# A change to a kernel

A Trainium2 kernel in Tile. Each change is traced through the code before it is run; then its result is given, and at the end why.

## The inputs

From the reference program:

~~~python
D_MODEL = 1024
BATCH = 1
SEQ = 1024
DEPTH = 2
HEAD_DIM = 64
M_HEADS = 4
M_DIM = 64
CONV_WIDTH = 4
CHUNK = 128
S_HEADS = 8
S_KV_HEADS = 2
WINDOW = 128
D_HEADS = 4
D_QK = 32
D_V = 64
Q_BLOCK = 128
ROPE_THETA = 10000.0
D_FF = 4 * D_MODEL
EPS = 1e-6
M_WIDTH = M_HEADS * M_DIM
S_WIDTH = S_HEADS * HEAD_DIM
S_KV_WIDTH = S_KV_HEADS * HEAD_DIM
D_QK_WIDTH = D_HEADS * 2 * D_QK
D_WIDTH = D_HEADS * D_V
MIX_WIDTH = M_WIDTH + S_WIDTH + D_WIDTH
SPLIT_SIZES = (M_WIDTH, M_WIDTH, M_WIDTH, M_WIDTH, M_HEADS, M_HEADS,
               S_WIDTH, S_KV_WIDTH, S_KV_WIDTH,
               D_QK_WIDTH, D_QK_WIDTH, D_WIDTH)
IN_WIDTH = sum(SPLIT_SIZES)
kernel_name = 'hybrid_mlstm_swa_diffattn_block'
_drawn_inputs = setup_inputs
def setup_inputs(seed: int = 0) -> dict:
    key = jax.random.key(seed)
    ks = jax.random.split(key, 21)
    f32 = jnp.float32
    def nrm(k, shape, scale):
        return jax.random.normal(k, shape, f32) * scale
    def gain(k, shape):
        return 1.0 + 0.02 * jax.random.normal(k, shape, f32)
    return {
        'x': jax.random.normal(ks[0], (BATCH, SEQ, D_MODEL), f32),
        'w_in': nrm(ks[1], (DEPTH, D_MODEL, IN_WIDTH), D_MODEL ** -0.5),
        'conv_w': nrm(ks[2], (DEPTH, CONV_WIDTH, 2 * M_WIDTH), CONV_WIDTH ** -0.5),
        'conv_b': nrm(ks[3], (DEPTH, 2 * M_WIDTH), 0.01),
        'i_bias': nrm(ks[4], (DEPTH, M_HEADS), 0.1),
        'f_bias': 3.0 + nrm(ks[5], (DEPTH, M_HEADS), 0.5),
        'm_norm_g': gain(ks[6], (DEPTH, M_WIDTH)),
        'sinks': nrm(ks[7], (DEPTH, S_HEADS), 0.5),
        'lam_q1': nrm(ks[8], (DEPTH, D_QK), 0.1),
        'lam_k1': nrm(ks[9], (DEPTH, D_QK), 0.1),
        'lam_q2': nrm(ks[10], (DEPTH, D_QK), 0.1),
        'lam_k2': nrm(ks[11], (DEPTH, D_QK), 0.1),
        'sub_g': gain(ks[12], (DEPTH, D_V)),
        'w_out': nrm(ks[13], (DEPTH, MIX_WIDTH, D_MODEL), MIX_WIDTH ** -0.5),
        'w_up': nrm(ks[14], (DEPTH, D_MODEL, D_FF), D_MODEL ** -0.5),
        'w_down': nrm(ks[15], (DEPTH, D_FF, D_MODEL), D_FF ** -0.5),
        'g_pre_mix': gain(ks[16], (DEPTH, D_MODEL)),
        'g_post_mix': gain(ks[17], (DEPTH, D_MODEL)),
        'g_pre_mlp': gain(ks[18], (DEPTH, D_MODEL)),
        'g_post_mlp': gain(ks[19], (DEPTH, D_MODEL)),
    }
def setup_inputs(seed=0):
    import zlib
    import numpy as np
    out = dict(_drawn_inputs(seed))
    spreads = {}
    factors = {'conv_b': 8.0,
     'i_bias': 64.0,
     'm_norm_g': 15.801,
     'sinks': 34.022,
     'sub_g': 13.056,
     'g_post_mix': 2.798,
     'g_pre_mlp': 3.265,
     'g_post_mlp': 3.481}
    for name, (base, spread) in spreads.items():
        noise = np.random.default_rng([zlib.crc32(name.encode()), seed]).standard_normal(out[name].shape)
        drawn = base * np.exp(spread * noise) if base else spread * noise
        out[name] = __import__('jax').numpy.asarray(drawn.astype(out[name].dtype))
    for name, factor in factors.items():
        out[name] = (out[name] * factor).astype(out[name].dtype)
    return out
~~~

## The kernel

This version passes the check below. Parts that the changes do not touch are left out, as marked.

~~~python
import math
from contextlib import ExitStack, nullcontext
import numpy as np
import concourse.bass as bass
import concourse.tile as tile
from concourse import mybir
from concourse._compat import with_exitstack
F32 = mybir.dt.float32
F32R = mybir.dt.float32r
BF16 = mybir.dt.bfloat16
AF = mybir.ActivationFunctionType
ALU = mybir.AluOpType
AX = mybir.AxisListType
P = 128
T = 1024
DM = 1024
DFF = 4096
DEPTH = 2
EPS = 1e-6
NEG = -1e30
POS = 1e30
NT = T // P
EARLY = 100000
PB_IB, PB_FB, PB_SINK, PB_MG, PB_SUBG, PB_LAM = 0, 4, 8, 16, 272, 336
PB_W = 464
@with_exitstack
def hybrid_kernel(ctx: ExitStack, tc: tile.TileContext, x_in, w_t, w_g, w_v, w_out, w_up, w_down,
                  pb, cv, gains, g_mlp, rope_t, masks, out):
    nc = tc.nc
    PSUM = bass.MemoryType.PSUM
    tc.cur_priority = 100000
    cst = ctx.enter_context(tc.tile_pool(name="cst", bufs=1))
    sm = ctx.enter_context(tc.tile_pool(name="sm", bufs=1))
    st = ctx.enter_context(tc.tile_pool(name="st", bufs=3))
    st8 = ctx.enter_context(tc.tile_pool(name="st8", bufs=5))
    pools = {}
    def pool(tag, bufs, space=None):
        kw = {} if space is None else {"space": space}
        pools[tag] = ctx.enter_context(tc.tile_pool(name="p_" + tag, bufs=bufs, **kw))
    pool("big", 6)
    pool("whl", 2)
    pool("wd", 4)
    pool("ws", 4)
    pool("e", 4)
    pool("at", 2)
    pool("pt", 2)
    pool("ev", 6)
    pool("raw", 2)
    pool("od", 3)
    pool("ys", 1)
    pool("mo", 1)
    pool("yy", 2)
    pool("mm", 2, PSUM)
    pool("ad", 2, PSUM)
    pool("as", 2, PSUM)
    pool("pvd", 1, PSUM)
    pool("pvs", 1, PSUM)
    dr = ctx.enter_context(tc.tile_pool(name="dr", bufs=2, space=bass.MemoryType.DRAM))
    nc.scalar.preload_act_table_set("natural_log_exp_and_others")
    def new(tag, shape, name, dt=F32):
        return pools[tag].tile(list(shape), dt, name=name, tag=tag)
    def BIG(name, dt=F32R):
        return new("big", (P, 4096), name, dt)
    def BIG3(name, dt=F32R):
        return BIG(name, dt).rearrange("p (t c) -> p t c", t=4)
    def EV(name, dt=F32, shape=(P, 512)):
        return new("ev", shape, name, dt)
    def PS(tag, name):
        return new(tag, (P, 512), name)
    def ahead(n):
        return tc.high_priority(offset=n) if n else nullcontext()
    def split(hi, lo, src):
        nc.scalar.copy(hi, src)
        nc.vector.tensor_sub(lo, src, hi.bitcast(F32))
    def load_split(hi, lo, src):
        raw = lo.bitcast(F32)
        nc.sync.dma_start(raw, src)
        nc.scalar.copy(hi, raw)
        nc.vector.tensor_sub(lo, raw, hi.bitcast(F32))
    def load_w(hi, lo, src, step, gain=None):
        for c in range(0, hi.shape[1], step):
            with ahead(1000):
                r = new("raw", (P, step), "rw")
                nc.sync.dma_start(r, src[:, c:c + step])
            with ahead(1000):
                if gain is None:
                    split(hi[:, c:c + step], lo[:, c:c + step], r)
                    continue
                for j in range(step // P):
                    cs, rj, g = slice(c + j * P, c + j * P + P), r[:, j * P:j * P + P], gain[:, c // P + j:c // P + j + 1]
                    nc.scalar.activation(hi[:, cs], rj, AF.Copy, scale=g)
                    nc.vector.scalar_tensor_tensor(out=lo[:, cs], in0=rj, scalar=g, in1=hi[:, cs].bitcast(F32),
                                                   op0=ALU.mult, op1=ALU.subtract)
    x_tiles = {}
    def load_x(t):
        with ahead(5000):
            x_tiles[t] = new("e", (P, DM), "xt")
            nc.sync.dma_start(x_tiles[t], x_in[t * P:(t + 1) * P, :])
    load_x(0)
    mk = cst.tile([P, 5 * P], F32, name="mk")
    with ahead(5000):
        nc.sync.dma_start(mk[:, 0:P], masks[:, 0:P])
    nc.sync.dma_start(mk[:, P:5 * P], masks[:, P:5 * P])
    ident = mk[:, 0:P]
    tri_u = mk[:, P:2 * P]
    sel_l = mk[:, 2 * P:3 * P]
    jj = mk[:, 3 * P:4 * P]
    m_st = mk[:, 4 * P:5 * P]
    mdif = cst.tile([P, 512], F32, name="mdif")
    nc.vector.memset(mdif[:, 0:384], 0.0)
    nc.sync.dma_start(mdif[:, 384:512], masks[:, 6 * P:7 * P])
    m_swa = cst.tile([P, 2 * P], F32, name="m_swa")
    nc.sync.dma_start(m_swa, masks[:, 5 * P:7 * P])
    m_cur = m_swa[:, P:2 * P]
    mhalf = cst.tile([P, 8], F32, name="mhalf")
    nc.vector.memset(mhalf, -0.5)
    def rstd_of(ss, n, eps=EPS):
        rs = st.tile([P, n], F32, name="rs", tag="rs")
        nc.gpsimd.tensor_scalar(rs, ss, eps, None, ALU.add)
        nc.gpsimd.tensor_tensor(out=rs, in0=rs, in1=mhalf[:, 0:n], op=ALU.pow)
        return rs
    def rstd_row(src):
        junk = EV("junk", BF16, (P, 1024))
        ss = st.tile([P, 1], F32, name="ss", tag="ss")
        nc.scalar.activation(junk, src, AF.Square, scale=1.0 / 32.0, accum_out=ss)
        return rstd_of(ss, 1)
    def pre_norm_transpose(src, g, h, hT, lT, t):
        rs = rstd_row(src)
        if g is None:
            nc.scalar.activation(h, src, AF.Copy, scale=rs)
        else:
            scale_gain(h, src, rs, g)
        transpose_split(h, hT, lT, t)
    def transpose_split(h, hT, lT, t):
        for b in range(2):
            tr = PS("as", "tr")
            for j in range(4):
                k = b * 4 + j
                nc.tensor.transpose(tr[:, j * P:(j + 1) * P], h[:, k * P:(k + 1) * P], ident)
            split(hT[:, t, b * 512:(b + 1) * 512], lT[:, t, b * 512:(b + 1) * 512], tr)
    def load_gain(dst, l, j):
        nc.scalar.dma_start(dst, gains[l, j:j + 1, :].partition_broadcast(P))
    def load_gain_halves(l, j):
        gs = []
        for hf in range(2):
            g = EV("gh")
            nc.scalar.dma_start(g, gains[l, j:j + 1, hf * 512:(hf + 1) * 512].partition_broadcast(P))
            gs.append(g)
        return gs
    def scale_gain(out, src, rs, g):
        if not isinstance(g, list):
            nc.vector.scalar_tensor_tensor(out=out, in0=src, scalar=rs, in1=g, op0=ALU.mult, op1=ALU.mult)
            return
        for hf in range(2):
            hs = slice(hf * 512, (hf + 1) * 512)
            nc.vector.scalar_tensor_tensor(out=out[:, hs], in0=src[:, hs], scalar=rs, in1=g[hf], op0=ALU.mult, op1=ALU.mult)
    hT = [BIG3(f"hT{i}") for i in range(2)]
    lT = [BIG3(f"lT{i}") for i in range(2)]
# ... lines 159 to 169 left out
    def first_norm(t):
        if t not in x_tiles:
            load_x(t)
        pre_norm_transpose(x_tiles[t], g0, x_tiles[t], hT[t // 4], lT[t // 4], t % 4)
    first_norm(0)
    x_cur = x_in
    for l in range(DEPTH):
        lam_init = 0.8 - 0.6 * math.exp(-0.3 * l)
        last_layer = l == DEPTH - 1
        pbt = sm.tile([P, PB_W], F32, name="pbt")
        nc.scalar.dma_start(pbt, pb[l:l + 1, :].partition_broadcast(P))
        cvt = sm.tile([P, 4, 5], F32, name="cvt")
        nc.scalar.dma_start(cvt, cv[l])
        lamp = EV("lamp", F32, (P, 2, 32))
        nc.vector.tensor_mul(lamp, pbt[:, PB_LAM:PB_LAM + 64].rearrange("p (a b) -> p a b", a=2),
                             pbt[:, PB_LAM + 64:PB_LAM + 128].rearrange("p (a b) -> p a b", a=2))
        lams = sm.tile([P, 2], F32, name="lams")
        nc.vector.tensor_reduce(out=lams, in_=lamp, axis=AX.X, op=ALU.add)
        lame = sm.tile([P, 2], F32, name="lame")
        nc.scalar.activation(lame, lams, AF.Exp)
        nlam = sm.tile([P, 1], F32, name="nlam")
        nc.vector.tensor_sub(nlam, lame[:, 1:2], lame[:, 0:1])
        nc.vector.tensor_scalar(nlam, nlam, -lam_init, None, ALU.add)
        nsk = sm.tile([P, 8], F32, name="nsk")
        nc.vector.tensor_scalar(nsk, pbt[:, PB_SINK:PB_SINK + 8], -1.0, None, ALU.mult)
        subg = pbt[:, PB_SUBG:PB_SUBG + 64]
        nc.vector.tensor_scalar(subg, subg, 1.0 - lam_init, 8.0, ALU.mult, ALU.mult)
        d_rope = [dr.tile([8, 16, 2, 2, T], F32, name=f"d_rope{i}") for i in range(2)]
        s_ropeq = dr.tile([8, 32, 2, 2, T], F32, name="s_ropeq")
        s_ropek = dr.tile([2, 32, 2, 2, T], F32, name="s_ropek")
        m_qk = dr.tile([NT, P, 4, P], F32, name="m_qk")
        m_v = dr.tile([T, 390], F32, name="m_v")
        m_g = dr.tile([T, 256], F32, name="m_g")
        m_rows = dr.tile([NT, 2, 4, P], F32, name="m_rows")
        mix_d = dr.tile([2, P, T], F32, name="mix_d")
        x_mid = dr.tile([T, DM], F32, name="x_mid")
        x_new = dr.tile([T, DM], F32, name="x_new") if not last_layer else out
        def proj_tiles(*groups):
            wts = []
            for idx, _, _, _, wtag in groups:
                for i in idx:
                    if wtag == "whl":
                        w = new("whl", (P, 2, 1024), "wt", F32R)
                        hi, lo = w[:, 0], w[:, 1]
                    else:
                        hi, lo = (new(wt_, (P, 1024), "wt", F32R) for wt_ in wtag)
                    load_w(hi, lo, w_t[l, i], 512)
                    wts.append((hi, lo))
            for half in range(2):
                wi = iter(wts)
                for idx, evac, tables, rtag, _ in groups:
                    if tables is not None:
                        with ahead(1000):
                            tab = new(rtag[1], (P, 2, 512), "tab")
                            nc.sync.dma_start(tab, rope_t[tables, :, :, half * 512:(half + 1) * 512])
                    qs = []
                    for i in idx:
                        hi, lo = next(wi)
                        q = PS("mm", "pt")
                        n = 0
                        for k in range(8):
                            kc = slice(k * P, (k + 1) * P)
                            for a, b in ((hi[:, kc], hT[half][:, :, kc]), (hi[:, kc], lT[half][:, :, kc]),
                                         (lo[:, kc], hT[half][:, :, kc])):
                                nc.tensor.matmul(q, lhsT=a, rhs=b, start=n == 0, stop=n == 23)
                                n += 1
                        qs.append(q)
                        if tables is None:
                            with ahead(1000):
                                evac(i, half, q)
                    if tables is not None:
                        with ahead(1000):
                            evac(half, qs, tab, rtag[0])
        def hi_lo(r, store):
            hi = r[:, 0].bitcast(F32R)
            nc.scalar.copy(hi, r[:, 1])
            store(0)
            nc.vector.tensor_sub(r[:, 1], r[:, 1], r[:, 0])
            store(1)
        def rope_pair(d, h0, nh, low_first=False):
            def f(half, qs, tab, tag):
                qa, qb = qs
                c, sn = tab[:, 0], tab[:, 1]
                hs = slice(half * 512, (half + 1) * 512)
                ra, rb = (new(tag, (P, 2, 512), "rot") for _ in range(2))
                t = EV("t")
                nc.vector.tensor_mul(ra[:, 1], qa, c)
                nc.vector.tensor_mul(rb[:, 1], qa, sn)
# ... lines 258 to 265 left out
        def rope_single(d):
            def f(half, qs, tab, tag):
                q, = qs
                c, sn = tab[:, 0], tab[:, 1]
                hs = slice(half * 512, (half + 1) * 512)
                r = new(tag, (P, 2, 512), "rot")
                t = EV("t")
                nc.vector.tensor_mul(r[:, 1], q, c)
                nc.vector.tensor_mul(t[0:64], q[64:128], sn[64:128])
# ... lines 275 to 277 left out
                def store(s_):
                    for x_ in range(2):
                        nc.sync.dma_start(d[:, :, x_, s_, hs].rearrange("h p n -> (h p) n"), r[x_ * 64:(x_ + 1) * 64, s_])
# ... lines 281 to 283 left out
        gi = sm.tile([P, 4, NT], F32, name="gi")
        gf = sm.tile([P, 4, NT], F32, name="gf")
# ... lines 286 to 289 left out
        def nat_mm(q, t, w_of, n):
            i = 0
            for k in range(8):
                lh = hT[t // 4][:, t % 4, k * P:(k + 1) * P]
                ll = lT[t // 4][:, t % 4, k * P:(k + 1) * P]
                wh, wl = w_of(k)
                for a, b in ((lh, wh), (lh, wl), (ll, wh)):
                    nc.tensor.matmul(q[:, 0:n], lhsT=a, rhs=b, start=i == 0, stop=i == 23)
                    i += 1
        def g2(t):
            q = PS("mm", "pg")
            nat_mm(q, t, lambda k: (wg[k][:, 0], wg[k][:, 1]), 392)
            with ahead(EARLY):
                nc.vector.tensor_add(gi[:, :, t], q[:, 0:4], pbt[:, PB_IB:PB_IB + 4])
                nc.vector.tensor_add(gf[:, :, t], q[:, 4:8], pbt[:, PB_FB:PB_FB + 4])
                qs_ = q[:, 8:136].rearrange("p (h c) -> p h c", h=2)
                vs = v6s[:, t].rearrange("p (h c) -> p h c", h=2)
                split(vs[:, :, 0:64], vs[:, :, 64:128], qs_)
                qd_ = q[:, 136:392].rearrange("p (h c) -> p h c", h=4)
                split(v6d[:, t, :, 0:64], v6d[:, t, :, 64:128], qd_)
        def sc32(name):
            return sm.tile([P, 32], F32, name=name)
        def v3(a):
            return a.rearrange("p (h c) -> p h c", h=4)
        em, ws, dec, u_g = sc32("em"), sc32("ws"), sc32("dec"), sc32("u_g")
        def gating():
            gif = gi.rearrange("p h c -> p (h c)")
            gff = gf.rearrange("p h c -> p (h c)")
            gt_ = EV("gtmp")
            free = iter(range(0, 512, 32))
            def tmp(n=1):
                o = next(free)
                for _ in range(n - 1):
                    next(free)
                return gt_[:, o:o + 32 * n]
# ... lines 325 to 336 left out
            nc.tensor.transpose(put[0:32, 0:P], u_g, ident)
            ut = EV("ut", F32, (32, P))
            nc.vector.tensor_copy(ut, put[0:32, 0:P])
            cmt = EV("cmt", F32, (32, P))
            nc.vector.tensor_tensor_scan(out=cmt, data0=ut, data1=ut, initial=-3e38, op0=ALU.max, op1=ALU.max)
            pcm = PS("as", "pcm")
# ... lines 343 to 354 left out
            mbig = tmp()
            nc.vector.tensor_max(v3(mbig), mprev, rep[:, 1])
            mx_g = tmp()
            nc.vector.tensor_max(v3(mx_g), mprev, v3(bcum[:, 1]))
            nmx = tmp()
            nc.vector.tensor_scalar(nmx, mx_g, -1.0, None, ALU.mult)
            amp = tmp()
            nc.vector.tensor_add(v3(amp), mprev, v3(nmx))
            nc.vector.tensor_add(em, bcum[:, 0], mx_g)
            nc.vector.tensor_scalar(em, em, -87.0, None, ALU.max)
            nc.scalar.activation(em, em, AF.Exp, scale=-1.0)
            nc.vector.tensor_sub(ws, u_g, mbig)
            nc.scalar.activation(ws, ws, AF.Exp)
            nc.vector.tensor_sub(v3(dec), mprev, v3(mbig))
            nc.scalar.activation(dec, dec, AF.Exp)
            prw = PS("as", "prw")
            nc.tensor.transpose(prw[0:32, 0:P], nmx, ident)
            nc.tensor.transpose(prw[0:32, P:2 * P], amp, ident)
            rows = EV("rows", F32, (32, 2, P))
            nc.vector.tensor_copy(rows.rearrange("p a c -> p (a c)"), prw[0:32, 0:2 * P])
            for a in range(2):
                for h in range(4):
                    nc.sync.dma_start(m_rows[:, a, h if a == 0 else (h % 2) * 2 + h // 2, :], rows[h * NT:(h + 1) * NT, a])
        dst = {}
        def diff_load(h, hf):
            ks = []
            if hf == 0:
                k_ = new("wd", (P, 2, 512), "ks", F32R)
                src = d_rope[1][2 * h:2 * h + 2, :, :, :, 0:512]
                nc.sync.dma_start(k_[0:32].bitcast(F32), src[:, :, :, 0].rearrange("m p x n -> (p x) m n"))
                nc.sync.dma_start(k_[32:96].bitcast(F32), src.rearrange("m p x s n -> (p x s) m n"))
                ks = [k_[:, m] for m in range(2)]
            else:
                for m in range(2):
                    k_ = new("wd", (P, T), "ks", F32R)
                    src = d_rope[1][2 * h + m]
                    nc.sync.dma_start(k_[0:32].bitcast(F32), src[:, :, 0].rearrange("p x n -> (p x) n"))
                    nc.sync.dma_start(k_[32:96].bitcast(F32), src.rearrange("p x s n -> (p x s) n"))
                    ks.append(k_)
            q_ = new("wd", (P, 2, 512), "qs", F32R)
            src = d_rope[0][2 * h:2 * h + 2, :, :, :, hf * 512:(hf + 1) * 512]
            nc.sync.dma_start(q_[0:32].bitcast(F32), src[:, :, :, 1].rearrange("m p x n -> (p x) m n"))
            nc.sync.dma_start(q_[32:96].bitcast(F32), src.rearrange("m p x s n -> (p x s) m n"))
            return ks, q_
        drd = {}
        def dtag(k, h, g):
            return "as" if h * 4 + g < 11 and k >= 2 else "ad"
        def diff1(h, g, opnd, i):
            ks, qs = opnd
            es = dst.setdefault((h, g), [])
            if i == 0:
                drd[h, g] = st8.tile([P, 2, 2], F32, name="rd", tag="rd")
            rd = drd[h, g][:, i]
            q = 2 * g + i
            L = (q + 1) * P
            nch = (L + 511) // 512
            den = st.tile([P, 2], F32, name="den", tag="den")
            emap = []
            for m in range(2):
                e = new("e", (P, T), "e")
                nb = st.tile([P, 2], F32, name="nb", tag="nb")
                for c in range(nch):
# ... lines 417 to 420 left out
                    nc.tensor.matmul(sp[:, 0:w], lhsT=qs[0:96, m, (q % 4) * P:(q % 4 + 1) * P],
                                     rhs=ks[m][0:96, c0:c0 + w], start=True, stop=True)
                    mask = mdif[:, 512 - n:512] if c == nch - 1 else mdif[:, 0:1].broadcast_to([P, 512])
                    nc.vector.tensor_tensor_reduce(out=e[:, c0:c0 + n], in0=sp[:, 0:n], in1=mask,
# ... lines 425 to 430 left out
            r1 = st.tile([P, 1], F32, name="r1", tag="r1")
# ... lines 432 to 436 left out
        def diff2(h, g):
            es = dst[h, g]
            pv = PS("pvd", "pv")
            for kp in range(g + 1):
# ... lines 441 to 449 left out
                at = new("at", (P, 2, 512), "at", F32R)
                split(at[:, 0], at[:, 1], tr)
                for j in range(2):
                    kb = 2 * kp + j
                    for s in range(2):
                        nc.tensor.matmul(pv[:, 0:256], lhsT=v6d[:, kb, h], rhs=at[:, s, j * 256:(j + 1) * 256],
                                         start=kb == 0 and s == 0, stop=kb == 2 * g + 1 and s == 1)
            ot = new("od", (P, 256), "ot")
            nc.scalar.copy(ot, pv[:, 0:256])
            dst[h, g] = ot
        def diff3(h, g):
            ot = dst[h, g]
            nat = PS(dtag(3, h, g), "nat")
            for i in range(2):
                nc.tensor.matmul(nat[:, i * P:(i + 1) * P], lhsT=ot[:, i * P:(i + 1) * P], rhs=jj, start=True, stop=True)
            ss = st.tile([P, 2], F32, name="ss2", tag="ss2")
            on = new("od", (P, 256), "on")
            for i in range(2):
                nc.scalar.activation(on[:, 128 + i * 64:192 + i * 64], nat[:, i * P:i * P + 64], AF.Square,
                                     scale=drd[h, g][:, i, 0:1], accum_out=ss[:, i:i + 1])
            rs = rstd_of(ss, 2, 64 * EPS)
            nc.gpsimd.tensor_mul(rs, rs, drd[h, g][:, :, 0])
            for i in range(2):
                nc.vector.scalar_tensor_tensor(out=on[:, i * 64:(i + 1) * 64], in0=nat[:, i * P:i * P + 64],
                                               scalar=rs[:, i:i + 1], in1=subg, op0=ALU.mult, op1=ALU.mult)
            dst[h, g] = on
        def diff4(h, g):
            on = dst[h, g]
            tb = PS(dtag(4, h, g), "tb")
            for i in range(2):
                nc.tensor.transpose(tb[0:64, i * P:(i + 1) * P], on[:, i * 64:(i + 1) * 64], ident)
            o = new("od", (P, 256), "oo")
            nc.scalar.copy(o[0:64], tb[0:64, 0:256])
            nc.sync.dma_start(mix_d[h // 2, (h % 2) * 64:(h % 2) * 64 + 64, g * 256:(g + 1) * 256], o[0:64])
        mxs = {}
        def mx_tile(grp, t):
            if (grp, t) not in mxs:
                mxs[grp, t] = new("e", (P, 2, 4, P), "mxl", F32R)
            return mxs[grp, t]
        sst = {}
        sop = {}
        ptn = [0]
        def swa_load(kv, hf):
            if hf == 0:
                kk = []
                for s_ in range(2):
                    k_ = new("ws", (P, T), "kk", F32R)
                    for j in range(2):
                        nc.sync.dma_start(k_[j::2].bitcast(F32), s_ropek[kv, :, :, s_].rearrange("p x n -> (p x) n"))
                    kk.append(k_)
                sop["k"] = kk
            qq = []
            for pr in range(2):
                w = new("ws", (P, 2, 512), "qq", F32R)
                h0 = kv * 4 + pr * 2
                nc.sync.dma_start(w.bitcast(F32), s_ropeq[h0:h0 + 2, :, :, :, hf * 512:(hf + 1) * 512]
                                  .rearrange("m p x s n -> (p x s) m n"))
                qq.append(w)
            sop["q"] = qq
        def swa1(kv, i):
# ... lines 510 to 512 left out
            nsink = nsk[:, kv * 4:kv * 4 + 4]
            k0 = max(i - 1, 0) * P
            n = P if i == 0 else 2 * P
            mask = m_cur if i == 0 else m_swa
            e = new("pt", (P, 4, 256), "es")
            sst[kv, i] = e
            nb = st.tile([P, 4], F32, name="nb4", tag="nb4")
            es_ = st.tile([P, 4], F32, name="es4", tag="es4")
            den = st.tile([P, 4], F32, name="den4", tag="den4")
            for pr in range(2):
                sp = PS("as", "ss")
                pp = slice(pr * 2, pr * 2 + 2)
                for m in range(2):
                    o = sp[:, m * 256:(m + 1) * 256]
                    for s in range(2):
                        nc.tensor.matmul(o, lhsT=qq[pr][:, m, (i % 4) * P:(i % 4 + 1) * P],
                                         rhs=kk[s][:, k0:k0 + 256], start=s == 0, stop=s == 1)
                for m in range(2):
                    hh = pr * 2 + m
# ... lines 532 to 538 left out
            nc.vector.tensor_sub(es_, nb, nsink)
            nc.scalar.activation(es_, es_, AF.Exp)
            nc.vector.tensor_add(den, den, es_)
            nc.vector.reciprocal(den, den)
            for hh in range(4):
                if hh == 0:
                    nc.scalar.activation(e[:, hh, 0:n], e[:, hh, 0:n], AF.Copy, scale=den[:, hh:hh + 1])
                else:
                    nc.vector.tensor_scalar(e[:, hh, 0:n], e[:, hh, 0:n], den[:, hh:hh + 1], None, ALU.mult)
        def swa2(kv, i):
            e = sst[kv, i]
            pv = PS("pvs", "pvs")
            nb_ = 1 if i == 0 else 2
            for j in range(nb_):
                kb = i if i == 0 else i - 1 + j
                tr = PS("as", "trs")
                for hh in range(4):
                    nc.tensor.transpose(tr[:, hh * P:(hh + 1) * P], e[:, hh, j * P:(j + 1) * P], ident)
                pt = sb_pt[ptn[0] % 2]
                ptn[0] += 1
                split(pt[:, 0], pt[:, 1], tr)
                for s in range(2):
                    nc.tensor.matmul(pv, lhsT=v6s[:, kb, kv * P:(kv + 1) * P], rhs=pt[:, s],
                                     start=j == 0 and s == 0, stop=j == nb_ - 1 and s == 1)
            y = new("ys", (64, 512), "ys")
            nc.scalar.copy(y, pv[64:128])
            y4 = y.rearrange("p (a b c) -> p a b c", a=2, b=2)
            p4 = pv.rearrange("p (a b c) -> p a b c", a=2, b=2)
            yy = new("yy", (P, 2, P), "yy")
            for b in range(2):
                nc.vector.tensor_add(yy[b * 64:(b + 1) * 64], y4[:, :, b, :], p4[0:64, :, b, :])
            mx = mx_tile(kv, i)
            k0 = 2 if kv == 0 else 0
            split(mx[:, 0, k0:k0 + 2], mx[:, 1, k0:k0 + 2], yy)
        zprev = {}
        def sigmoid(s, y):
            nc.vector.tensor_scalar(s, y, -44.0, None, ALU.max)
            nc.scalar.activation(s, s, AF.Exp, scale=-1.0)
            nc.scalar.activation(s, s, AF.Ln, bias=1.0)
            nc.scalar.activation(s, s, AF.Exp, scale=-1.0)
        def conv_evac(i, half, q):
            j = i - 9
            z = EV("z", F32, (P, 515))
            if half == 0:
                nc.gpsimd.memset(z[:, 0:3], 0.0)
            else:
                nc.scalar.copy(z[:, 0:3], zprev[j])
            nc.scalar.copy(z[:, 3:515], q)
            y = EV("yc")
            nc.scalar.activation(y, q, AF.Identity, scale=cvt[:, j, 3:4], bias=cvt[:, j, 4:5])
            if half == 0:
                zp = sm.tile([P, 3], F32, name=f"zp{j}")
                nc.scalar.copy(zp, z[:, 512:515])
                zprev[j] = zp
            for w in range(3):
                nc.vector.scalar_tensor_tensor(out=y, in0=z[:, w:w + 512], scalar=cvt[:, j, w:w + 1], in1=y,
                                               op0=ALU.mult, op1=ALU.add)
            s = EV("sg")
            sigmoid(s, y)
            if j >= 2:
# ... lines 599 to 603 left out
        def nat_group(idx, evac):
            wv = []
            for j in range(2):
                w = new("whl", (P, 2, 1024), "wv", F32R)
                load_w(w[:, 0], w[:, 1], w_v[l, idx, :, 1024 * j:1024 * j + 1024], 512)
                wv.append(w.rearrange("p s (k c) -> p s k c", k=4))
            for t in range(NT):
                q = PS("mm", "pn")
                nat_mm(q, t, lambda k: (wv[k // 4][:, 0, k % 4], wv[k // 4][:, 1, k % 4]), 256)
                with ahead(1000):
                    evac(t, q[:, 0:256])
        def mv_evac(t, q):
            y = EV("mv")[:, 0:390]
            y4 = y.rearrange("p (a b n) -> p a b n", a=2, b=3)
            nc.gpsimd.memset(y4[:, :, 1], 0.0)
            nc.gpsimd.memset(y4[:, :, 0:3:2, 64:65], 1.0)
            nc.scalar.copy(y4[:, :, 0:3:2, 0:64], q.rearrange("p (a b n) -> p a b n", a=2, b=2))
            nc.sync.dma_start(m_v[t * P:(t + 1) * P, :], y)
        def mo_evac(t, q):
            y = EV("mo")[:, 0:256]
            sigmoid(y, q)
            nc.vector.tensor_mul(y, y, pbt[:, PB_MG:PB_MG + 256])
            nc.sync.dma_start(m_g[t * P:(t + 1) * P, :], y)
        mst = {}
        def mlstm_init():
            b0 = BIG("mb0", F32)
            b1 = BIG("mb1", F32)
            mst["qk"] = [b0[:, j * 512:(j + 1) * 512].rearrange("p (j n) -> p j n", j=4) for j in range(2)]
            mst["qbd"] = [b0[:, 1024 + j * 512:1536 + j * 512].rearrange("p (a b n) -> p a b n", a=2, b=2) for j in range(2)]
            mst["rb"] = [b0[:, 2048 + j * 512:2560 + j * 512].rearrange("p (h n) -> p h n", h=4) for j in range(2)]
            mst["v1"] = [b0[:, 3072 + j * 390:3462 + j * 390].rearrange("p (a b n) -> p a b n", a=2, b=3) for j in range(2)]
            mst["ai"] = [b1[:, j * 256:(j + 1) * 256].rearrange("p (a n) -> p a n", a=2) for j in range(2)]
            mst["wk"] = [b1[:, 512 + j * 256:768 + j * 256].rearrange("p (h n) -> p h n", h=4) for j in range(2)]
            mst["sg"] = [b1[:, 1024 + j * 256:1280 + j * 256] for j in range(2)]
            mst["hm"] = [b1[:, 1536 + j * 512:2048 + j * 512].rearrange("p (s h n) -> p s h n", s=2, h=4) for j in range(2)]
            mst["out"] = new("mo", (P, 2, T), "mo")
            mst["stt"] = b1[:, 3072:3332].rearrange("p (a b n) -> p a b n", a=2, b=2)
            nc.gpsimd.memset(mst["stt"], 0.0)
            for j in range(2):
                for b in range(2):
                    nc.gpsimd.memset(mst["qbd"][j][(1 - b) * 64:(2 - b) * 64, :, b, :], 0.0)
        def mlstm1(c):
            cc = slice(c * P, (c + 1) * P)
            qk, qbd, rb, v1, ai, sg = (mst[n][c % 2] for n in ("qk", "qbd", "rb", "v1", "ai", "sg"))
            nc.sync.dma_start(qk, m_qk[c])
            for b in range(2):
# ... lines 650 to 666 left out
            if c < NT - 1:
                kn = PS("ad", "kn")
                for p_ in range(2):
                    nc.tensor.transpose(kn[:, p_ * P:(p_ + 1) * P], qk[:, 2 + p_], ident)
                nc.vector.tensor_mul(mst["wk"][c % 2], kn[:, 0:256].rearrange("p (h n) -> p h n", h=4),
                                     v3(ws)[:, :, c:c + 1].broadcast_to([P, 4, 64]))
        def mlstm2(c):
            rb, v1, ai, wk, hm, sg = (mst[n][c % 2] for n in ("rb", "v1", "ai", "wk", "hm", "sg"))
            stt = mst["stt"]
            nat = PS("pvd", "natm")
            for p_ in range(2):
# ... lines 678 to 684 left out
            if c < NT - 1:
# ... lines 686 to 690 left out
                for p_ in range(2):
                    for b in range(2):
                        rr = slice(b * 64, b * 64 + 64)
                        nc.vector.scalar_tensor_tensor(out=stt[rr, p_, b], in0=stt[rr, p_, b],
                                                       scalar=v3(dec)[rr, p_ * 2 + b, c:c + 1],
# ... lines 696 to 698 left out
            dn = st.tile([P, 4], F32, name="dn", tag="dn")
# ... lines 700 to 702 left out
            ss = st.tile([P, 4], F32, name="ss4", tag="ss4")
            nc.vector.tensor_mul(hm[:, 0], natv[:, :, 0:64], dn.unsqueeze(2).broadcast_to([P, 4, 64]))
            nc.scalar.activation(hm[:, 1], hm[:, 0], AF.Square, scale=0.125)
            nc.vector.tensor_reduce(out=ss, in_=hm[:, 1], axis=AX.X, op=ALU.add)
            rs = rstd_of(ss, 4)
            nc.vector.tensor_mul(hm[:, 0], hm[:, 0], rs.unsqueeze(2).broadcast_to([P, 4, 64]))
            nc.vector.tensor_mul(hm[:, 0], hm[:, 0], sg.rearrange("p (h n) -> p h n", h=4))
        def mlstm3(c):
            hm = mst["hm"][c % 2]
            tb = PS("ad", "tbm")
            for p_ in range(2):
                nc.tensor.transpose(tb[:, p_ * P:(p_ + 1) * P],
                                    hm[:, 0, 2 * p_:2 * p_ + 2].rearrange("p h n -> p (h n)"), ident)
            nc.scalar.copy(mst["out"][:, :, c * P:(c + 1) * P], tb[:, 0:256].rearrange("p (k n) -> p k n", k=2))
        mix_kt = (6, 7, 2, 3, 4, 5, 0, 1)
        def out_group(k0, slots, first, fin):
            wo = []
            nk = 4
            for k in range(nk):
                if slots[k] == "whl":
                    w = new("whl", (P, 2, DM), "wo", F32R)
                    hi, lo = w[:, 0], w[:, 1]
                else:
                    hi = new(slots[k], (P, DM), "woh", F32R)
                    lo = new(slots[k], (P, DM), "wol", F32R)
                kt = mix_kt[k0 + k]
                load_w(hi, lo, w_out[l, kt * P:(kt + 1) * P, :], 512)
                wo.append((hi, lo))
            for t in range(NT):
                ts = slice(t * P, (t + 1) * P)
                mx = mxs[k0 // 4, t]
                with ahead(EARLY):
                    if k0 == 0:
                        load_split(mx[:, 0, 0:2], mx[:, 1, 0:2], mix_d[:, :, ts].rearrange("k p n -> p k n"))
                    else:
                        split(mx[:, 0, 2:4], mx[:, 1, 2:4], mst["out"][:, :, ts])
                for n in range(2):
                    q = PS("mm", "po")
                    i = 0
                    for k in range(nk):
                        for a, b in ((0, 0), (0, 1), (1, 0)):
                            mm = nc.tensor.matmul(q, lhsT=mx[:, a, k], rhs=wo[k][b][:, n * 512:(n + 1) * 512],
                                                  start=i == 0, stop=i == 3 * nk - 1)
                            i += 1
                    if fin is not None and n == 0 and t >= 2:
                        with ahead(1000), tc.issue_after(mm.ins):
                            fin[1](t - 2)
                    a = acc[t // 4][:, t % 4, n * 512:(n + 1) * 512]
                    with ahead(EARLY):
                        if first:
                            nc.scalar.copy(a, q)
                        else:
                            nc.vector.tensor_add(a, a, q)
                if fin is not None:
                    with ahead(1000):
                        fin[0](t)
            if fin is not None:
                with ahead(1000):
                    for t in range(NT - 2, NT):
                        fin[1](t)
        def sdest(i):
            return (s_ropek, 0) if i == 8 else (s_ropeq, (i - 4) * P)
# ... lines 765 to 782 left out
        def e_swa():
            ssteps = [(kv, i) for kv in range(2) for i in range(NT)]
            for i in range(len(ssteps) + 1):
                if i < len(ssteps):
                    swa1(*ssteps[i])
                if i >= 1:
                    swa2(*ssteps[i - 1])
                yield
        def e_mlstm():
            mlstm_init()
            for c in range(NT + 2):
                if c < NT:
                    mlstm1(c)
                if 1 <= c <= NT:
                    mlstm2(c - 1)
                if c >= 2:
                    mlstm3(c - 2)
                yield
        def run(*gens):
            def pri(g, n):
                it = iter(g)
                while True:
                    with ahead(n):
                        try:
                            next(it)
                        except StopIteration:
                            return
                    yield
            lists = [(pri(g, early), n) for g, n, early in gens]
            done = [0] * len(lists)
            while any(d < n for d, (_, n) in zip(done, lists)):
                j = min((j for j in range(len(lists)) if done[j] < lists[j][1]), key=lambda j: (done[j] + 1) / lists[j][1])
                next(lists[j][0], None)
                done[j] += 1
            for g, _ in lists:
# ... lines 818 to 820 left out
        def get_acc():
            acc.extend(BIG3(f"acc{i}", F32) for i in range(2))
        def p_d():
            proj_tiles(((0, 1), rope_pair(d_rope[0], 0, 8, True), 0, ("e", "at"), "whl"),
                       ((2, 3), rope_pair(d_rope[1], 0, 8), 1, ("e", "at"), ("wd", "ws")))
        def p_g2():
            for k in range(8):
# ... lines 828 to 833 left out
                if l == 0:
                    split(w[:, 0], w[:, 1], wg0[k // 2][:, k % 2])
                else:
                    load_w(w[:, 0], w[:, 1], w_g[l, :, k, :], 392)
                wg.append(w)
            for t in range(NT):
# ... lines 840 to 843 left out
        def p_s():
            proj_tiles(((8,), rope_single(s_ropek), 3, ("ws", "pt"), "whl"))
            proj_tiles(((4, 5), rope_pair(s_ropeq, 0, 4), 2, ("ws", "pt"), "whl"))
            proj_tiles(((6, 7), rope_pair(s_ropeq, 4, 4), 2, ("ws", "pt"), "whl"))
        def p_m():
            proj_tiles(((9, 10), conv_evac, None, None, "whl"))
            proj_tiles(((11, 12), conv_evac, None, None, "whl"))
        def p_g1():
            nat_group(0, mv_evac)
            nat_group(1, mo_evac)
# ... lines 854 to 863 left out
        get_acc()
        out_group(0, ("whl", "whl", "wd", "wd"), True, None)
        g_post = new("at", (P, DM), "g_post")
        load_gain(g_post, l, 1)
        gk = sm.tile([P, 8], F32, name="gk")
# ... lines 869 to 872 left out
        def post_mix(t):
            a = acc[t // 4][:, t % 4, :]
            xt = new("pt", (P, DM), "xt2")
            nc.sync.dma_start(xt, x_src[t * P:(t + 1) * P, :])
            ag = new("at", (P, DM), "ag")
            nc.vector.tensor_mul(ag, a, g_post)
            rs = rstd_row(a)
            nc.vector.scalar_tensor_tensor(out=xt, in0=ag, scalar=rs, in1=xt, op0=ALU.mult, op1=ALU.add)
            nc.sync.dma_start(x_mid[t * P:(t + 1) * P, :], xt)
            rs = rstd_row(xt)
            nc.scalar.activation(a, xt, AF.Copy, scale=rs)
        def post_mix_tr(t):
            transpose_split(acc[t // 4][:, t % 4, :], h2[t // 4], h2[2 + t // 4], t % 4)
# ... lines 886 to 890 left out
        def up(w, us, half):
            q = PS("mm", "pu")
            n = 0
            for k in range(8):
                kc = slice(k * P, (k + 1) * P)
                for a, b in ((0, 0), (0, 2), (1, 0)):
                    nc.tensor.matmul(q, lhsT=w[:, a, kc], rhs=h2[b + half][:, :, kc], start=n == 0, stop=n == 23)
                    n += 1
            r = EV("r")
            nc.scalar.activation(r, q, AF.Relu)
            hs = slice(half * 512, (half + 1) * 512)
            nc.scalar.activation(us[0][:, hs], r, AF.Square)
            nc.vector.tensor_mul(r, r, r)
# ... lines 904 to 907 left out
        for c in range(len(ffs)):
            final = c == len(ffs) - 1
            nf = len(ffs[c])
            U = []
            W = []
            for f in range(nf):
                w = new("whl", (P, 2, 1024), "wu", F32R)
                load_w(w[:, 0], w[:, 1], w_up[l, ffs[c][f]], 512, gk)
                W.append(w)
                U.append([new(utag[f * 2 + s], (P, T), "u", F32R) for s in range(2)])
# ... lines 918 to 922 left out
            D = []
            for f in range(nf):
                r0 = ffs[c][f] * P
                hi = new("wd", (P, DM), "wdh", F32R)
                lo = new("ws", (P, DM), "wdl", F32R)
                load_w(hi, lo, w_down[l, r0:r0 + P, :], 512)
                D.append((hi, lo))
            if final:
                gt = [load_gain_halves(l, 2)]
# ... lines 932 to 937 left out
            def down_mm(q, t, n, f, i):
                for a, b in ((0, 0), (0, 1), (1, 0)):
                    nc.tensor.matmul(q, lhsT=U[f][a][:, t * P:(t + 1) * P], rhs=D[f][b][:, n * 512:(n + 1) * 512],
                                     start=i == 0, stop=i == 3 * nf - 1)
                    i += 1
                return i
            def down_evac(q, t, n):
                a = acc2[t // 4][:, t % 4, n * 512:(n + 1) * 512]
                with ahead(EARLY if final else 0):
                    if c == 0:
                        nc.scalar.copy(a, q)
                    else:
                        nc.vector.tensor_add(a, a, q)
                if final and n == 1:
                    with ahead(EARLY):
                        post_mlp(t)
            def post_mlp(t):
# ... lines 955 to 957 left out
                if last_layer:
                    ag = ag2[:, t % 2]
                    for hf in range(2):
                        hs = slice(hf * 512, (hf + 1) * 512)
                        nc.vector.tensor_mul(ag[:, hs], a[:, hs], gt[0][hf])
                    rs = rstd_row(a)
                    for hf in range(2):
                        hs = slice(hf * 512, (hf + 1) * 512)
                        nc.vector.scalar_tensor_tensor(out=ag[:, hs], in0=ag[:, hs], scalar=rs, in1=xt[:, hs], op0=ALU.mult, op1=ALU.add)
                        nc.sync.dma_start(x_new[t * P:(t + 1) * P, hs], ag[:, hs])
# ... lines 968 to 991 left out
def _rope_tables():
    pos = np.arange(T, dtype=np.float32)
    out = np.empty((4, P, 2, T), np.float32)
    for w, d in ((0, 32), (2, 64)):
        half = d // 2
        inv = np.power(10000.0, (-np.arange(half, dtype=np.float32) * np.float32(2.0) / np.float32(d)).astype(np.float64))
        inv = inv.astype(np.float32)
        ang = (inv[np.arange(P) % half][:, None] * pos[None, :]).astype(np.float64)
        for j, v in enumerate((np.cos(ang), np.sin(ang))):
            out[w, :, j, :] = (-(d ** -0.5) * v).astype(np.float32)
            out[w + 1, :, j, :] = v.astype(np.float32)
    return out
def _masks():
    r = np.arange(P)[:, None]
    c = np.arange(P)[None, :]
    m = np.zeros((P, 7, P), np.float32)
    m[:, 0] = r == c
    m[:, 1] = r <= c
    m[127, 2] = 1.0
    m[:, 3] = (c < 64) & ((r % 64) == c)
    m[:, 4] = np.where(r <= c, 0.0, NEG)
    m[:, 5] = np.where(c > r, 0.0, POS)
    m[:, 6] = np.where(c <= r, 0.0, POS)
    return m.reshape(P, 7 * P)
def _layout(inp):
# ... lines 1017 to 1023 left out
    def halves(cols, d):
        c = cols.reshape(-1, 2, d // 2)
        return [c[:, 0].reshape(-1), c[:, 1].reshape(-1)]
# ... lines 1027 to 1035 left out
    a["w_v"] = w_in[:, :, vcols].reshape(DEPTH, 8, P, 2, 256).transpose(0, 3, 2, 1, 4).reshape(DEPTH, 2, P, 2048)
    a["w_out"] = f["w_out"]
    a["w_up"] = f["w_up"].reshape(DEPTH, 8, P, 32, P).transpose(0, 3, 2, 1, 4).reshape(DEPTH, 32, P, 1024)
    a["w_down"] = f["w_down"]
# ... lines 1040 to 1049 left out
_INS = ["x", "w_t", "w_g", "w_v", "w_out", "w_up", "w_down", "pb", "cv", "gains", "g_mlp", "rope", "masks"]
def kernel(**inputs):
# ... lines 1052 to 1056 left out
    for name in _INS:
        a = lay[name]
        arrays[f"in_{name}_dram"] = a
        args.append(nc.dram_tensor(f"in_{name}_dram", a.shape, mybir.dt.from_np(a.dtype), kind="ExternalInput").ap())
    args.append(nc.dram_tensor("out_0_dram", (T, DM), F32, kind="ExternalOutput").ap())
# ... lines 1062 to 1066 left out
~~~

## The check

Each version is built for the chip and then run in the instruction-level simulator with its race detector on. The run must end, and the outputs must be finite and agree with the reference within bounds. A version can fail by a data race, a semaphore race, a deadlock, NaN or inf, wrong values, a read of memory that it has not written, or a refusal by the build. The simulator fills memory that was never written with NaN and refuses most reads of bytes that still belong to an earlier tile. Tile gives a tile its slot at its first write; tiles of one tag take their slots in the order in which the code first writes them, while other ready work may be reordered; a deadlock over slots is found when the kernel is built.

## Change 1, to the kernel above

~~~diff
--- before.py
+++ after.py
@@ -47,9 +47,8 @@
     pool("ev", 6)
     pool("raw", 2)
     pool("od", 3)
-    pool("ys", 1)
     pool("mo", 1)
-    pool("yy", 2)
+    pool("do", 1)
     pool("mm", 2, PSUM)
     pool("ad", 2, PSUM)
     pool("as", 2, PSUM)
@@ -72,15 +71,10 @@
     def split(hi, lo, src):
         nc.scalar.copy(hi, src)
         nc.vector.tensor_sub(lo, src, hi.bitcast(F32))
-    def load_split(hi, lo, src):
-        raw = lo.bitcast(F32)
-        nc.sync.dma_start(raw, src)
-        nc.scalar.copy(hi, raw)
-        nc.vector.tensor_sub(lo, raw, hi.bitcast(F32))
-    def load_w(hi, lo, src, step, gain=None):
+    def load_w(hi, lo, src, step, gain=None, stage="raw"):
         for c in range(0, hi.shape[1], step):
             with ahead(1000):
-                r = new("raw", (P, step), "rw")
+                r = new(stage, (P, step), "rw")
                 nc.sync.dma_start(r, src[:, c:c + step])
             with ahead(1000):
                 if gain is None:
@@ -201,7 +195,6 @@
         m_v = dr.tile([T, 390], F32, name="m_v")
         m_g = dr.tile([T, 256], F32, name="m_g")
         m_rows = dr.tile([NT, 2, 4, P], F32, name="m_rows")
-        mix_d = dr.tile([2, P, T], F32, name="mix_d")
         x_mid = dr.tile([T, DM], F32, name="x_mid")
         x_new = dr.tile([T, DM], F32, name="x_new") if not last_layer else out
         def proj_tiles(*groups):
@@ -376,6 +369,7 @@
                 for h in range(4):
                     nc.sync.dma_start(m_rows[:, a, h if a == 0 else (h % 2) * 2 + h // 2, :], rows[h * NT:(h + 1) * NT, a])
         dst = {}
+        d_out = new("do", (P, 2, T), "do")
         def diff_load(h, hf):
             ks = []
             if hf == 0:
@@ -478,9 +472,7 @@
             tb = PS(dtag(4, h, g), "tb")
             for i in range(2):
                 nc.tensor.transpose(tb[0:64, i * P:(i + 1) * P], on[:, i * 64:(i + 1) * 64], ident)
-            o = new("od", (P, 256), "oo")
-            nc.scalar.copy(o[0:64], tb[0:64, 0:256])
-            nc.sync.dma_start(mix_d[h // 2, (h % 2) * 64:(h % 2) * 64 + 64, g * 256:(g + 1) * 256], o[0:64])
+            nc.scalar.copy(d_out[(h % 2) * 64:(h % 2) * 64 + 64, h // 2, g * 256:(g + 1) * 256], tb[0:64, 0:256])
         mxs = {}
         def mx_tile(grp, t):
             if (grp, t) not in mxs:
@@ -560,11 +552,11 @@
                 for s in range(2):
                     nc.tensor.matmul(pv, lhsT=v6s[:, kb, kv * P:(kv + 1) * P], rhs=pt[:, s],
                                      start=j == 0 and s == 0, stop=j == nb_ - 1 and s == 1)
-            y = new("ys", (64, 512), "ys")
+            y = EV("ys", F32, (64, 512))
             nc.scalar.copy(y, pv[64:128])
             y4 = y.rearrange("p (a b c) -> p a b c", a=2, b=2)
             p4 = pv.rearrange("p (a b c) -> p a b c", a=2, b=2)
-            yy = new("yy", (P, 2, P), "yy")
+            yy = EV("yy", F32, (P, 2, P))
             for b in range(2):
                 nc.vector.tensor_add(yy[b * 64:(b + 1) * 64], y4[:, :, b, :], p4[0:64, :, b, :])
             mx = mx_tile(kv, i)
@@ -726,16 +718,14 @@
                     hi = new(slots[k], (P, DM), "woh", F32R)
                     lo = new(slots[k], (P, DM), "wol", F32R)
                 kt = mix_kt[k0 + k]
-                load_w(hi, lo, w_out[l, kt * P:(kt + 1) * P, :], 512)
+                load_w(hi, lo, w_out[l, kt * P:(kt + 1) * P, :], 512, stage="ev" if first else "raw")
                 wo.append((hi, lo))
             for t in range(NT):
                 ts = slice(t * P, (t + 1) * P)
                 mx = mxs[k0 // 4, t]
                 with ahead(EARLY):
-                    if k0 == 0:
-                        load_split(mx[:, 0, 0:2], mx[:, 1, 0:2], mix_d[:, :, ts].rearrange("k p n -> p k n"))
-                    else:
-                        split(mx[:, 0, 2:4], mx[:, 1, 2:4], mst["out"][:, :, ts])
+                    ks, src = (slice(0, 2), d_out) if k0 == 0 else (slice(2, 4), mst["out"])
+                    split(mx[:, 0, ks], mx[:, 1, ks], src[:, :, ts])
                 for n in range(2):
                     q = PS("mm", "po")
                     i = 0
~~~

### Trace

1. The hunks, in order.
 - Pools: `ys` (1 × 2 KiB) and `yy` (2 × 1 KiB) go; `do` (one buffer) arrives.
 - `load_split` goes; `load_w` gains `stage="raw"`, the tag of its staging tile.
 - The DRAM tile `mix_d` goes.
 - `d_out = new("do", (P, 2, T), "do")`, one per layer, F32.
 - `diff4`: the `od` tile `oo` and its DMA go; ScalarE copies `tb[0:64, 0:256]` straight into `d_out`.
 - `swa2`: `y` and `yy` become tiles of the six-slot `ev` tag.
 - `out_group`: the stage is `ev` when `first`; the mix operand comes by `split` from `d_out` or from `mst["out"]`.

2. Space. `d_out` takes 2·1024·4 = 8192 bytes per partition; the removed pools held 2048 + 2·1024 = 4096. Growth is 4096 bytes.
 Printed pools before, in bytes: big 98304; whl, wd, ws and e 16384 each (65536); at 8192; pt 8192; ev 6·2080 (the 515-column `z`, padded to 32) = 12480; raw 4096; od 3072; ys 2048; mo 8192; yy 2048. Sum 212160.
 `cst` has 2560+2048+1024+32 = 5664; `sm` about 3008; `st` about 1056; `st8` 160. Total about 222048.
 After the change it is about 226144. The Trainium skill (SBUF) gives 224 KiB active = 229376 and about 208 KiB usable after the descriptor scratch.
 Does 208 KiB (212992) bind? The old printed total already exceeds it by 9 KB and that version builds, so the scratch is not taken in full here. The line that decides this is in the omitted part of `kernel`. Against 229376 about 3232 bytes remain; omitted small tiles in `cst`, `sm` or `st` come out of that. No printed line overruns the limit, but this margin is thin.

3. Size of the `ev` slots. `ys` is (64, 512) F32 = 2048 bytes, `yy` (128, 2, 128) = 1024, `rw` (128, 512) = 2048. All are at most the 2060 of `z`, so the slot does not grow.

4. Who writes `d_out`? `d_out[(h % 2) * 64:(h % 2) * 64 + 64, h // 2, g * 256:(g + 1) * 256]`.
 - h=0, g=0: partitions 0–63, k=0, columns 0–255.
 - h=1, g=2: partitions 64–127, k=0, columns 512–767.
 - h=3, g=3: partitions 64–127, k=1, columns 768–1023.
 Four heads by four groups fill 2 × 2 × 4 blocks, which is the whole tile. The old DMA addressed `mix_d[h // 2, (h % 2) * 64 : ..., g * 256 : ...]`, and the old load turned "k p n" into "p k n". Index for index, the new layout gives the operand the same bytes.

5. Is the ScalarE copy legal? The input is PSUM partitions 0–63 and the output starts at partition 0 or 64, a quadrant boundary. The shape is (64, 256) on both sides. The kernel already shifts 64 partitions on this engine in `nc.scalar.copy(y, pv[64:128])`, in the other direction. Output to SBUF raises no PSUM write rule, and `tb` is read by the same engine as before, so the bank dependency is of the same kind.

6. Order of the write and the read. The `split` for tile t reads `d_out[:, :, ts]`; t=0 needs g=0 of all heads, t=5 needs g=2, t=7 needs g=3. Could `with ahead(EARLY)` lift it above the `diff4` copies? Priority chooses among ready instructions; Tile tracks the tile's accesses, and the copies precede `out_group(0, ...)` in code provided the diff generator is drained first. The draining lines of `run` and the call sites are omitted in part, but the old `mix_d` load needed the same code order. The RAW edge from `d_out` to ScalarE's copy and VectorE's subtract is generated. VectorE's read of data written by ScalarE gets a semaphore wait from Tile.

7. Reuse of the single `do` slot across the two layers. Layer 1's first `diff4` write waits for the release of layer 0's tile, whose last readers are the splits at t=7 in layer 0's `out_group(0)`. Those come before layer 1 in code and depend on nothing of layer 1. No cycle forms.

8. `split` operands in `out_group`: `mx[:, 0, 0:2]` is (128, 2, 128), and `d_out[:, :, ts]` is (128, 2, 128). For k0=4 the slice is 2:4 and the source `mst["out"]`, as in the old else branch. `hi` is written by ScalarE as F32R, `lo` by VectorE as `src - hi`. Both SBUF inputs of the subtract start at partition 0, so the cross-quadrant hang in the Trainium skill (VectorE) does not apply. Indices 2:4 of the group 0 tile are filled by `swa2` with kv=0, so the matmuls over k=0..3 find every slice written.

9. Can `ev` deadlock with the added tiles? Only tiles alive in program order count, since first writes in a tag follow code order.
 - `swa2`: `y` and `yy` are live together, both finished within the call; two of six slots. The generators yield between steps, not inside `swa2`.
 - `conv_evac`: `z`, `y`, `s` and perhaps one more in omitted lines, all inside one call; `proj_tiles` has no yield.
 - `gating`: `gtmp`, `ut`, `cmt`, `rows`, at most four.
 - `mo` and `mv`: one each.
 The gain halves `gh` for the final MLP are asked for after the attention part of the layer and do not straddle `swa2`.

10. The `ev` staging in `out_group(0)`. There are 4 k × 2 chunks = 8 `rw` tiles. Tile 1 is loaded by DMA, then split into a `whl` slot. Suppose `whl` is still held by the value weights: that holder's remaining readers precede this code and take `ev` slots that precede `rw` in tag order, so they get theirs first. A `wd` slot held by the `ks`/`qs` tiles is likewise freed by earlier matmuls, whose chain uses `od`, `at` and `e`. Each `rw` dies after its own split, so the seventh takes the first one's slot. The earliest unfinished instruction never waits on later code.

11. `od` ring: requests now run `ot`, `on` per item instead of `ot`, `on`, `oo`. Fewer tiles are live at once, so three slots suffice where they did before. The printed text has no other call of `load_split`, and no other use of `mix_d`, `ys` or `yy` as tags.

12. Forecast. No missing writer, illegal operand or slot cycle was found. The riskiest new access is the early `split` of `d_out[:, :, ts]`; the `nc.scalar.copy(d_out[...], tb[0:64, 0:256])` lines cover all 16 blocks earlier in the code and Tile orders them. The residual risk is the space margin of about 3 KB, which hangs on omitted lines. A pass is expected.

Verdict before the run: it passes the check (chance of passing: 86 in 100).

### Result

The version deadlocked.

~~~text
DeadlockException: Deadlock detected!
Tile gk_16222 (needed by I-16223, InstDMACopy from kernel.py::859) is waiting for a slot of tag 'gk' (without tag= or offset=, a tile's tag is its name) of pool 'sm' (bufs=1); all of that tag's slots are held by gk_5470.
Tile rw_5488 (needed by I-5489, InstDMACopy from kernel.py::78) is waiting for a slot of tag 'raw' of pool 'p_raw' (bufs=2); all of that tag's slots are held by rw_5478, rw_5482.
Tile mxl_4269 (needed by I-5348, InstTensorCopy from kernel.py::72) is waiting for a slot of tag 'e' of pool 'p_e' (bufs=4); all of that tag's slots are held by mxl_3927, mxl_3986, mxl_4093, mxl_4156.
Tile nsk_11079 (needed by I-11080, InstTensorScalarPtr from kernel.py::188) is waiting for a slot of tag 'nsk' (without tag= or offset=, a tile's tag is its name) of pool 'sm' (bufs=1); all of that tag's slots are held by nsk_183.
Tile woh_5476 (needed by I-5480, InstTensorCopy from kernel.py::72) is waiting for a slot of tag 'ws' of pool 'p_ws' (bufs=4); all of that tag's slots are held by kk_4498, kk_4501, qq_4843, qq_4845.
Tile yy_4724 (needed by I-4725, InstTensorTensor from kernel.py::561) is waiting for a slot of tag 'ev' of pool 'p_ev' (bufs=6); all of that tag's slots are held by ys_4722, yy_4266, yy_4379, yy_4438, yy_4561, yy_4611.
Tile pvs_4816 (needed by I-4824, InstMatmult from kernel.py::553) is waiting for a slot of tag 'pvs' (without tag= or offset=, a tile's tag is its name) of pool 'p_pvs' (bufs=1); all of that tag's slots are held by pvs_4703.
Tile ss_4960 (needed by I-4961, InstMatmult from kernel.py::520) is waiting for a slot of tag 'as' of pool 'p_as' (bufs=2); all of that tag's slots are held by trs_4880, trs_4889.
If the tiles on a line above must be live at the same time, raise bufs= for their tag or give some of them another tag.
  line 1052, in kernel: with tile.TileContext(nc) as tc:
~~~

## Trying a fix

Tag `e` has four slots, all held by the `mxl` tiles of group 0, t=0 to 3; `mxl_4269` is t=4. Only the `out_group(0)` matmuls free them, and these need `wo`, staged through `stage="ev" if first else "raw"`. The `ev` line names `yy_4266`, `yy_4379`, `yy_4438`, `yy_4561`, `yy_4611`, `ys_4722` as holders and `yy_4724` waiting. Those are `swa2` tiles: each `yy` lives until its split into an `mxl` tile that has no slot. The `rw` tiles come after every `yy` in the code, so the order of tag `ev` puts them behind `yy_4724`: a cycle. The `gk`, `raw`, `ws` and `nsk` lines follow from it. The weights of group 0 need a stage independent of `swa2`; `raw` is one, while more `ev` slots cost thin space. The other `load_w` calls use `raw` already.

~~~diff
--- before.py
+++ after.py
@@ -719,5 +719,5 @@
                     lo = new(slots[k], (P, DM), "wol", F32R)
                 kt = mix_kt[k0 + k]
-                load_w(hi, lo, w_out[l, kt * P:(kt + 1) * P, :], 512, stage="ev" if first else "raw")
+                load_w(hi, lo, w_out[l, kt * P:(kt + 1) * P, :], 512)
                 wo.append((hi, lo))
             for t in range(NT):
~~~

With `raw`, the eight `rw` tiles of group 0 wait only for earlier weight loads. The matmuls at t=0 then free the slot for `mxl_4269`, its split frees `yy_4266`, and the `ev` queue moves on. `d_out` is complete without any later `ev` tile. No slot is added, so space stays as in the failing version, whose margin of about 3 KB the deadlock may have hidden. An `ev` request in a left-out line is the other risk. A pass is likely. Chance of passing: 88 in 100.

The patched version passed the check.

The run confirms that the build orders everything and the outputs agree once group 0 stages in `raw`; the version was not run on a chip. The patch cures the fault. It gives up the `ev` staging and leaves the `stage` parameter of `load_w` unused; `d_out` and the moved `ys` and `yy` stay. "come after every `yy` in the code" rests on left-out call sites. Separate pools for `ys` and `yy` would be another place to mend, untested; at their old sizes they take 4096 bytes, more than the roughly 3232 that step 2 leaves.

## Why change 1 failed

The deciding rule is the given one that tiles of one tag take their slots in code order. A tile that waits in a shared tag therefore holds back every later tile of that tag, even one that the waiting tile itself depends on.

Before the change two things protected these lines. `ys` and `yy` had pools of their own, so a `ys` or `yy` tile that waited there held back no weight load in its tag. The weights of the first output group were staged in `raw`, a tag that `swa2` never asks for.

On a chip. The build stops while the instructions are being ordered, so no program exists and nothing reaches a chip.

The trace in hindsight. Step 9 failed on "`y` and `yy` are live together, both finished within the call". It took the end of the Python call for the tile's release. Its premise, "Only tiles alive in program order count", is false too: `yy` is released by its `split` into `mx`, and `mx_tile` draws on `pool("e", 4)`, while kv 0 alone asks for eight such tiles, read only in `out_group`.

Step 10 then claimed that the "earliest unfinished instruction never waits on later code". The split of the fifth tile does wait on later code. The printed `mx_tile`, `pool("e", 4)`, the four slices of the mix operand and the new `stage` argument were enough to suspect this; the place of the calls in the code is left out.

Step 12's "No missing writer, illegal operand or slot cycle was found" fell with them only as to the slot cycle. The space sum of step 2 for the printed pools before the change recounts to the same 212160 bytes, and the patched version, whose pools take 4096 bytes more, was built.

To carry over. When tiles are moved into a shared tag, follow each one to the instruction that releases it and ask whether that instruction needs a slot of another tag which only later code frees. If that later code's own staging tiles were put into the same shared tag, they queue behind the stalled tiles and, once these hold all of that tag's slots, close a cycle.
